# A change to a kernel

A Trainium2 kernel in Tile. Each change is traced through the code before it is run; then its result is given, and at the end why.

## The inputs

From the reference program:

~~~python
D_MODEL = 1024
BATCH = 1
SEQ = 512
DEPTH = 2
A_HEADS = 4
A_HEAD_DIM = 256
A_WIDTH = A_HEADS * A_HEAD_DIM
A_CHUNK = 64
CONV_WIDTH = 4
B_GROUPS = 4
B_GROUP_DIM = 256
B_WIDTH = B_GROUPS * B_GROUP_DIM
POOL_WINDOWS = (2, 4, 8, 16)
C_HEADS = 16
C_HEAD_DIM = 64
C_WIDTH = C_HEADS * C_HEAD_DIM
KV_RANK = 256
IDX_HEADS = 4
IDX_DIM = 64
TOP_K_MAX = 256
Q_BLOCK = 128
NUM_BUCKETS = 32
MAX_DISTANCE = 128
EPS = 1e-6
N_EVEN = (DEPTH + 1) // 2
N_ODD = DEPTH // 2
EVEN_SPLITS = (A_WIDTH, A_WIDTH, A_WIDTH, A_WIDTH, A_WIDTH, 2 * A_HEADS, B_WIDTH, B_WIDTH)
EVEN_IN = sum(EVEN_SPLITS)
ODD_SPLITS = (C_WIDTH, KV_RANK, IDX_HEADS * IDX_DIM, IDX_DIM, IDX_HEADS, C_WIDTH)
ODD_IN = sum(ODD_SPLITS)
kernel_name = 'hybrid_mlstm_pool_dsa_gated'
_drawn_inputs = setup_inputs
def setup_inputs(seed: int = 0) -> dict:
    key = jax.random.key(seed)
    ks = jax.random.split(key, 20)
    nrm = jax.random.normal
    f32 = jnp.float32
    b_i = 0.1 * nrm(ks[4], (N_EVEN, A_HEADS), f32)
    b_f = jnp.linspace(3.0, 6.0, A_HEADS, dtype=f32)[None] + 0.1 * nrm(ks[5], (N_EVEN, A_HEADS), f32)
    return {
        'x': nrm(ks[0], (BATCH, SEQ, D_MODEL), f32),
        'e_norm': 1.0 + 0.02 * nrm(ks[1], (N_EVEN, D_MODEL), f32),
        'e_w_in': nrm(ks[2], (N_EVEN, D_MODEL, EVEN_IN), f32) * D_MODEL ** -0.5,
        'e_conv': nrm(ks[3], (N_EVEN, CONV_WIDTH, 2 * A_WIDTH), f32) * CONV_WIDTH ** -0.5,
        'e_b_if': jnp.concatenate([b_i, b_f], axis=-1),
        'e_g_head': 1.0 + 0.02 * nrm(ks[6], (N_EVEN, A_HEADS, A_HEAD_DIM), f32),
        'e_w_pool': nrm(ks[7], (N_EVEN, B_GROUPS, B_GROUP_DIM, B_GROUP_DIM), f32) * B_GROUP_DIM ** -0.5,
        'e_s_pool': 1.0 + 0.02 * nrm(ks[8], (N_EVEN, B_WIDTH), f32),
        'e_w_out': nrm(ks[9], (N_EVEN, A_WIDTH + B_WIDTH, D_MODEL), f32) * (A_WIDTH + B_WIDTH) ** -0.5,
        'o_norm': 1.0 + 0.02 * nrm(ks[10], (N_ODD, D_MODEL), f32),
        'o_w_in': nrm(ks[11], (N_ODD, D_MODEL, ODD_IN), f32) * D_MODEL ** -0.5,
        'o_g_kv': 1.0 + 0.02 * nrm(ks[12], (N_ODD, KV_RANK), f32),
        'o_w_uk': nrm(ks[13], (N_ODD, KV_RANK, C_WIDTH), f32) * KV_RANK ** -0.5,
        'o_w_uv': nrm(ks[14], (N_ODD, KV_RANK, C_WIDTH), f32) * KV_RANK ** -0.5,
        'o_g_q': 1.0 + 0.02 * nrm(ks[15], (N_ODD, C_HEAD_DIM), f32),
        'o_g_k': 1.0 + 0.02 * nrm(ks[16], (N_ODD, C_HEAD_DIM), f32),
        'o_w_out': nrm(ks[17], (N_ODD, C_WIDTH, D_MODEL), f32) * C_WIDTH ** -0.5,
        'rel_bias': 0.5 * nrm(ks[18], (NUM_BUCKETS, C_HEADS), f32),
    }
def setup_inputs(seed=0):
    import zlib
    import numpy as np
    out = dict(_drawn_inputs(seed))
    spreads = {}
    factors = {'e_norm': 2.727,
     'e_g_head': 5.667,
     'e_s_pool': 6.663,
     'o_norm': 5.295,
     'o_g_kv': 8.0,
     'o_g_q': 8.0,
     'o_g_k': 8.0}
    for name, (base, spread) in spreads.items():
        noise = np.random.default_rng([zlib.crc32(name.encode()), seed]).standard_normal(out[name].shape)
        drawn = base * np.exp(spread * noise) if base else spread * noise
        out[name] = __import__('jax').numpy.asarray(drawn.astype(out[name].dtype))
    for name, factor in factors.items():
        out[name] = (out[name] * factor).astype(out[name].dtype)
    return out
~~~

## The kernel

This version passes the check below.

~~~python
import math
from contextlib import ExitStack
from functools import partial
import concourse.bass as bass
import concourse.tile as tile
from concourse import mybir
from concourse._compat import with_exitstack
F32 = mybir.dt.float32
F32R = mybir.dt.float32r
AF = mybir.ActivationFunctionType
ALU = mybir.AluOpType
AX = mybir.AxisListType
S = 512
D = 1024
NT = 4
NK = 8
EPS = 1e-6
BIG = 1e30
MARK = -3e38
O_IDENT, O_TMASK, O_TRI, O_SMASK, O_RC = 0, 128, 256, 384, 512
N_CONST, N_KEEP = 528, 256
def shape_constants():
    import numpy as np
    c = np.zeros((128, N_CONST), np.float32)
    i = np.arange(128)
    c[:, O_IDENT:O_IDENT + 128] = np.eye(128)
    c[:, O_TRI:O_TRI + 128] = i[:, None] <= i[None, :]
    c[:, O_SMASK:O_SMASK + 128] = np.where(i[:, None] <= i[None, :], 0.0, BIG)
    c[:, O_TMASK:O_TMASK + 128] = np.where(i[:, None] >= i[None, :], 0.0, -BIG)
    c[:, O_RC:O_RC + 16] = 1.0 / np.arange(1, 17)
    dist = np.maximum(np.arange(384) - 127, 0)
    large = 16 + (np.log(np.maximum(dist, 1) / 16.0) / math.log(8.0) * 16).astype(np.int32)
    bucket = np.where(dist < 16, dist, np.minimum(large, 31))
    onehot = np.zeros((32, 384), np.float32)
    onehot[bucket, np.arange(384)] = 1.0
    return c, onehot
ORDER_B = ("U01 z00 U00 U10 u11 z01 W0 Z10 Z21 z11 u21 w1 Z20 U20 W2 z30 u30 u31 z31 W3")
ORDER_A = ("z0 E0 k0 Q0 O0 W0 R0 Q1 k1 W1 R1 E1 v2 Y0 O1 Q2 k2 W2 k3 V3 z1 R2 q3 W3 R3 Y1")
ORDER = ("i1 i2 C i3 s10 q0 z0 k0 z2 v0 s11 v1 Z1 K1 Q1 s12 s13 s20 s21 s22 a00 Z3 s30 s23 s31 K2 s32 a01 a02 a10 s33 a12 a03 q2 V2 k3 a20 a23 a21 a13 a11 Q3 V3 a22 a33 a31 a32 y32 y31 y0 a30 y33 y30 y1 y2")
@with_exitstack
def trunk(ctx: ExitStack, tc: tile.TileContext, a: dict, out: bass.AP):
    nc = tc.nc
    V, A, G, T = nc.vector, nc.scalar, nc.gpsimd, nc.tensor
    per = ctx.enter_context(tc.tile_pool(name="per", bufs=1))
    wp = ctx.enter_context(tc.tile_pool(name="wp", bufs=3))
    sm = ctx.enter_context(tc.tile_pool(name="sm", bufs=2))
    PSUM = bass.MemoryType.PSUM
    ps = {}
    ps_pools = ExitStack()
    def psum_pools(**banks):
        ps_pools.close()
        ps.clear()
        for n, b in banks.items():
            ps[n] = ps_pools.enter_context(tc.tile_pool(name="ps_" + n, bufs=b, space=PSUM))
    ctx.callback(ps_pools.close)
    psum_pools(bg=4, mm=4)
    def bank(n):
        return ps[n].tile([128, 512], F32, name=n)
    def mm():
        return bank("mm")
    dr = ctx.enter_context(tc.tile_pool(name="dr", bufs=1, space=bass.MemoryType.DRAM))
    def bg():
        return bank("bg" if "bg" in ps else "tr")
    cst = per.tile([128, N_KEEP], F32, name="cst")
    ident = cst[:, O_IDENT:O_IDENT + 128]
    tmask = cst[:, O_TMASK:O_TMASK + 128]
    def bcast_rows(name, n):
        t = per.tile([128, n], F32, name="b_" + name)
        src = a[name]
        nc.sync.dma_start(t, bass.AP(tensor=src.tensor, offset=src.offset, ap=[[0, 128], [1, n]]))
        return t
    def load_small(name, shape):
        t = per.tile(shape, F32, name="s_" + name)
        nc.sync.dma_start(t, a[name])
        return t
    y_pool = ExitStack()
    py = y_pool.enter_context(tc.tile_pool(name="py", bufs=1))
    nm = y_pool.enter_context(tc.tile_pool(name="nm", bufs=1))
    mhalf = per.tile([128, 16], F32, name="mhalf")
    V.memset(mhalf, -0.5)
    def sub_f32r(dst, src, h):
        V.tensor_tensor(dst, src, h.bitcast(F32), op=ALU.subtract)
    def split(h, l, src):
        A.copy(h, src)
        sub_f32r(l, src, h)
    def inv_rms(dst, ss, n, eps=EPS, more=None):
        if more is None:
            V.tensor_scalar(ss, ss, eps, None, op0=ALU.add)
        else:
            V.tensor_scalar(ss, ss, more, eps, op0=ALU.add, op1=ALU.add)
        G.tensor_tensor(dst, ss, mhalf[:, :n], op=ALU.pow)
    def run(order, **step):
        for w in order.split():
            low_engine[0] = V if w[0].isupper() else G
            step[w[0].lower()](*map(int, w[1:]))
    low_engine = [G]
    def wtile(shape, loads, queue=nc.sync):
        n = math.prod(shape)
        raw = wp.tile([128, 1024], F32, name="raw", bufs=3)
        wh = wp.tile([128, 1024], F32R, name="wh")
        wl = wp.tile([128, 1024], F32R, name="wl")
        def view(t):
            t = t[:, :n]
            if len(shape) == 2:
                t = t.rearrange("p (x y) -> p x y", x=shape[0])
            return t
        for sl, src in loads:
            queue.dma_start(view(raw)[:, sl[0], sl[1]], src)
        A.copy(wh[:, :n], raw[:, :n])
        low_engine[0].tensor_tensor(wl[:, :n], raw[:, :n], wh[:, :n].bitcast(F32), op=ALU.subtract)
        return view(wh), view(wl)
    ALL = slice(None)
    def wrows(w, r0, nk, c0, n):
        return w[r0:r0 + 128 * nk, c0:c0 + n].rearrange("(k p) c -> p k c", p=128)
    def wcols(cols, kk, queue=nc.sync):
        loads, off = [], 0
        for w, c0, m in cols:
            loads.append(((ALL, slice(off, off + m)), wrows(w, 128 * kk[0], len(kk), c0, m)))
            off += m
        return wtile([len(kk), off], loads, queue)
    def dense_tok(act, ks, cols, evac, groups=(range(NT),), share=False):
        n = sum(x[2] for x in cols)
        step = min(1024 // n, len(ks))
        ws = {}
        def part(t, k0, ps):
            kk = ks[k0:k0 + step]
            if k0 not in ws:
                ws[k0] = wcols(cols, kk)
            wh, wl = ws[k0]
            for j, k in enumerate(kk):
                ah, al = act(k)
                ts = slice(128 * t, 128 * t + 128)
                first, last = (k0 + j == 0), (k0 + j == len(ks) - 1)
                T.matmul(ps, ah[:, ts], wh[:, j], start=first, stop=False)
                T.matmul(ps, ah[:, ts], wl[:, j], start=False, stop=False)
                T.matmul(ps, al[:, ts], wh[:, j], start=False, stop=last)
        for tts in groups:
            if share:
                two = mm().rearrange("p (u c) -> p u c", u=2)
                for u, t in enumerate(tts):
                    for k0 in range(0, len(ks), step):
                        part(t, k0, two[:, u])
                evac(tts[0], two)
                continue
            acc = {t: mm() for t in tts}
            for k0 in range(0, len(ks), step):
                for t in tts:
                    part(t, k0, acc[t][:, :n])
                    if k0 + step >= len(ks):
                        evac(t, acc[t])
    def dense_ch(act, w, c0, evac, r0=0):
        ps = mm()
        part_ch(act, wtile([NK, 128], [((ALL, ALL), wrows(w, r0, NK, c0, 128))]), range(NK), ps)
        evac(ps)
    def part_ch(act, w, ks, ps):
        wh, wl = w
        for j, k in enumerate(ks):
            ah, al = act(k)
            T.matmul(ps, wh[:, j], ah, start=(k == 0), stop=False)
            T.matmul(ps, wh[:, j], al, start=False, stop=False)
            T.matmul(ps, wl[:, j], ah, start=False, stop=(k == NK - 1))
    def dense_ch4(act, w, hf, evac, alloc):
        acc = [alloc(c) for c in range(4)]
        for k0 in range(0, NK, 2):
            wh, wl = wtile([2, 512], [((ALL, ALL), wrows(w, 128 * k0, 2, 512 * hf, 512))])
            for c in range(4):
                cs = slice(128 * c, 128 * c + 128)
                part_ch(act, (wh[:, :, cs], wl[:, :, cs]), (k0, k0 + 1), acc[c])
                if k0 == NK - 2:
                    evac(4 * hf + c, acc[c])
    y_h = py.tile([128, 8, S], F32R, name="y_h")
    y_l = py.tile([128, 8, S], F32R, name="y_l")
    y = lambda k: (y_h[:, k], y_l[:, k])
    xT = py.tile([128, NK, S], F32, name="xT")
    xn_h = per.tile([128, NK, S], F32R, name="xn_h")
    xn_l = per.tile([128, NK, S], F32R, name="xn_l")
    xn = lambda k: (xn_h[:, k], xn_l[:, k])
    ones = nm.tile([128, 128], F32, name="ones")
    V.memset(ones, 1.0)
    ssum = nm.tile([128, S], F32, name="ssum")
    r4 = per.tile([128, NT], F32, name="r4")
    r16 = per.tile([128, NT], F32, name="r16")
    r_bc = per.tile([128, S], F32, name="r_bc")
    def scaled(h, l, k, g):
        A.activation(h, xT[:, k], AF.Copy, scale=g[:, k:k + 1])
        V.scalar_tensor_tensor(l, xT[:, k], g[:, k:k + 1], h.bitcast(F32), op0=ALU.mult, op1=ALU.subtract)
    def squares(k):
        if k == 0:
            A.activation(ssum, xT[:, k], AF.Square, scale=1.0 / 32)
            return
        sq = nm.tile([128, S], F32, name="sq", bufs=2)
        A.activation(sq, xT[:, k], AF.Square, scale=1.0 / 32)
        (V if k == NK - 1 else G).tensor_tensor(ssum, ssum, sq, op=ALU.add)
    def norm_factors():
        p = bg()
        for t in range(NT):
            sums = T.matmul(p[:, t:t + 1], ssum[:, 128 * t:128 * t + 128], ones[:, 0:1], start=True, stop=True)
        ss = sm.tile([128, NT], F32, name="n_ss")
        V.tensor_scalar(ss, p[:, 0:NT], EPS, None, op0=ALU.add)
        G.tensor_tensor(r4, ss, mhalf[:, :NT], op=ALU.pow)
        dg = nm.tile([128, NT, 128], F32, name="n_dg", tag="sq", bufs=2)
        V.tensor_tensor(dg, ident[:, None, :].to_broadcast([128, NT, 128]),
                        r4[:, :, None].to_broadcast([128, NT, 128]), op=ALU.mult)
        p = bg()
        T.matmul(p, ones, dg.rearrange("p t c -> p (t c)"), start=True, stop=True)
        A.copy(r_bc, p)
        return sums
    warm = nm.tile([128, S], mybir.dt.bfloat16, name="warm")
    G.memset(warm, 0.0)
    pw = bg()
    for _ in range(9):
        T.matmul(pw, warm[:, 0:128], warm, start=True, stop=True)
    e_g = nm.tile([128, NK], F32, name="e_g")
    v0_acc = [mm() for _ in range(NT)]
    u0_acc = [bg() for _ in range(2)]
    xv = a["xT"].rearrange("(k p) t -> p k t", p=128)
    def arrive(k):
        nc.sync.dma_start(xT[:, k], xv[:, k])
        if k == 0:
            nc.sync.dma_start(e_g, a["e_norm"])
        scaled(y_h[:, k], y_l[:, k], k, e_g)
        squares(k)
    arrive(0)
    for k in range(NK):
        low_engine[0] = V if k % 2 == 0 else G
        wh, wl = wcols([(a["e_w_in"], 2048, 256), (a["e_w_in"], 5120, 264)], [k], nc.scalar if k < 2 else nc.sync)
        wh, wl = wh[:, 0], wl[:, 0]
        for n in {0: (1,), 1: (2, 3)}.get(k, (k + 2,)):
            if n < NK:
                arrive(n)
        if k == 1:
            nc.sync.dma_start(cst, a["consts"][:, 0:N_KEEP])
        if k == NK - 3:
            norm_factors()
        ah, al = y(k)
        st, sp = k == 0, k == NK - 1
        for t in range(NT):
            ts = slice(128 * t, 128 * t + 128)
            T.matmul(v0_acc[t][:, :264], ah[:, ts], wh[:, :264], start=st, stop=False)
            T.matmul(v0_acc[t][:, :264], ah[:, ts], wl[:, :264], start=False, stop=False)
            T.matmul(v0_acc[t][:, :264], al[:, ts], wh[:, :264], start=False, stop=sp)
        for c in range(2):
            cs = slice(264 + 128 * c, 392 + 128 * c)
            T.matmul(u0_acc[c], wh[:, cs], ah, start=st, stop=False)
            T.matmul(u0_acc[c], wl[:, cs], ah, start=False, stop=False)
            T.matmul(u0_acc[c], wh[:, cs], al, start=False, stop=sp)
    def normalise():
        for k in range(NK):
            xs = nm.tile([128, S], F32, name="sq", bufs=2)
            V.scalar_tensor_tensor(xs, xT[:, k], e_g[:, k:k + 1], r_bc, op0=ALU.mult, op1=ALU.mult)
            A.copy(xn_h[:, k], xs)
            (V, G)[k % 2].tensor_tensor(xn_l[:, k], xs, xn_h[:, k].bitcast(F32), op=ALU.subtract)
    x_one = dr.tile([NK, 128, S], F32, name="x_one")
    lines = dr.tile([16, 384], F32, name="lines")
    def bias_lines(pool):
        rb = pool.tile([32, 16], F32, name="rb")
        rb31 = pool.tile([32, 16], F32, name="rb31")
        oneh = pool.tile([32, 384], F32, name="oneh")
        nc.sync.dma_start(rb, a["rel_bias"])
        nc.sync.dma_start(oneh, a["onehot"])
        src = a["rel_bias"]
        nc.sync.dma_start(rb31, bass.AP(tensor=src.tensor, offset=src.offset + 31 * 16, ap=[[0, 32], [1, 16]]))
        V.tensor_tensor(rb, rb, rb31, op=ALU.subtract)
        p = bg()
        T.matmul(p[0:16, 0:384], rb, oneh, start=True, stop=True)
        lsb = pool.tile([16, 384], F32, name="lsb")
        A.copy(lsb, p[0:16, 0:384])
        nc.scalar.dma_start(lines, lsb)
    w_in, w_out = a["e_w_in"], a["e_w_out"]
    with ExitStack() as l0:
        pv = l0.enter_context(tc.tile_pool(name="pv", bufs=1))
        cst0 = pv.tile([128, N_CONST - N_KEEP], F32, name="cst0")
        nc.sync.dma_start(cst0, a["consts"][:, N_KEEP:])
        rc = cst0[:, O_RC - N_KEEP:O_RC - N_KEEP + 16]
        tri = cst0[:, O_TRI - N_KEEP:O_TRI - N_KEEP + 128]
        smask = cst0[:, O_SMASK - N_KEEP:O_SMASK - N_KEEP + 128]
        bif = bcast_rows("e_b_if", 8)
        conv = load_small("conv", [128, 16, 4])
        spool = load_small("spool", [128, 8])
        v_h = pv.tile([128, NT, 2, 258], F32R, name="v_h")
        v_l = pv.tile([128, NT, 2, 258], F32R, name="v_l")
        zb4 = pv.tile([128, NT, 2, 2], F32, name="zb4")
        V.memset(zb4, 0.0)
        V.memset(zb4[:, :, :, 0], 1.0)
        A.copy(v_h[:, :, :, 256:258], zb4)
        V.memset(zb4[:, :, :, 0], 0.0)
        V.tensor_copy(v_l[:, :, :, 256:258], zb4)
        gt = pv.tile([128, NT, 8], F32, name="gt")
        a_tok = pv.tile([128, NT, 4], F32, name="a_tok")
        e_negm = pv.tile([128, NT, 4], F32, name="e_negm")
        m_line = dr.tile([4, S], F32, name="m_line")
        def tok_v(h):
            e = h % 2
            def ev(t, ps):
                split(v_h[:, t, e, 0:256], v_l[:, t, e, 0:256], ps[:, 0:256])
            dense_tok(xn, range(NK), [(w_in, 2048 + 256 * h, 256)], ev)
        def tok_v_raw(h, t, ps):
            r = r4[:, t:t + 1]
            A.activation(v_h[:, t, h, 0:256], ps[:, 0:256], AF.Copy, scale=r)
            V.scalar_tensor_tensor(v_l[:, t, h, 0:256], ps[:, 0:256], r, v_h[:, t, h, 0:256].bitcast(F32),
                                   op0=ALU.mult, op1=ALU.subtract)
        def v0_gates():
            for t, ps in enumerate(v0_acc):
                V.scalar_tensor_tensor(gt[:, t], ps[:, 256:264], r4[:, t:t + 1], bif, op0=ALU.mult, op1=ALU.add)
                tok_v_raw(0, t, ps)
        def gate_chain():
            with tc.tile_pool(name="pg", bufs=1) as pg:
                f = gt[:, :, 4:8]
                nf = pg.tile([128, NT, 4], F32, name="nf")
                lf = pg.tile([128, NT, 4], F32, name="lf")
                V.scalar_tensor_tensor(nf, f, -1.0, f, op0=ALU.mult, op1=ALU.min)
                A.activation(nf, nf, AF.Exp)
                A.activation(nf, nf, AF.Ln, bias=ones[:, 0:1])
                V.scalar_tensor_tensor(lf, f, 0.0, nf, op0=ALU.min, op1=ALU.subtract)
                pb = bg()
                T.matmul(pb[:, 0:16], tri, lf.rearrange("p t h -> p (t h)"), start=True, stop=True)
                T.matmul(pb[:, 16:32], ones, lf.rearrange("p t h -> p (t h)"), start=True, stop=True)
                b = pg.tile([128, 2, NT, 4], F32, name="b_cum")
                V.tensor_copy(b, pb[:, 0:32].rearrange("p (a t h) -> p a t h", a=2, t=NT))
                tot, b = b[:, 1], b[:, 0]
                for t in range(1, NT):
                    if t > 1:
                        V.tensor_tensor(tot[:, t - 1], tot[:, t - 1], tot[:, t - 2], op=ALU.add)
                    V.tensor_tensor(b[:, t], b[:, t], tot[:, t - 1], op=ALU.add)
                V.tensor_tensor(a_tok, gt[:, :, 0:4], b, op=ALU.subtract)
                pa = bg()
                for t in range(NT):
                    T.transpose(pa[0:4, 128 * t:128 * t + 128], a_tok[:, t], ident)
                a_row = pg.tile([4, S], F32, name="a_row")
                V.tensor_copy(a_row, pa[0:4, :])
                m_row = pg.tile([4, S], F32, name="m_row")
                V.tensor_tensor_scan(m_row, a_row, a_row, 0.0, ALU.max, ALU.max)
                nc.gpsimd.dma_start(m_line, m_row)
                pm = bg()
                for t in range(NT):
                    T.transpose(pm[:, 4 * t:4 * t + 4], m_row[:, 128 * t:128 * t + 128], ident[0:4, 0:4])
                V.tensor_tensor(b, b, pm[:, 0:16].rearrange("p (t h) -> p t h", t=NT), op=ALU.add)
                A.activation(e_negm, b, AF.Exp, scale=-1.0)
        v0_gates()
        normalise()
        low_engine[0] = V
        dense_tok(y, range(NK), [(w_in, 2304, 256)], lambda t, ps: tok_v_raw(1, t, ps))
        gate_chain()
        bias_lines(pv)
        with tc.tile_pool(name="p0b", bufs=2) as pb_:
            ub = [pb_.tile([128, 16 + S], F32, name=f"ub{i}", bufs=1) for i in range(2)]
            for i in range(2):
                V.memset(ub[i][:, 0:16], 0.0)
            pl, sz = {}, {}
            def pool_u(g, c):
                win = 2 << g
                if g not in pl:
                    pl[g] = tuple(pb_.tile([128, 2, S], F32R, name=n) for n in ("pl_h", "pl_l"))
                pl_h, pl_l = pl[g]
                u = ub[c]
                def ev(ps):
                    if g == 0:
                        V.tensor_tensor(u[:, 16:], ps, r_bc, op=ALU.mult)
                    else:
                        A.copy(u[:, 16:], ps)
                    s, d = u, 1
                    while d < win:
                        s2 = pb_.tile([128, 16 + S], F32, name="ws", bufs=3)
                        G.tensor_tensor(s2[:, 2 * d - 1:], s[:, 2 * d - 1:], s[:, d - 1:16 + S - d], op=ALU.add)
                        s, d = s2, 2 * d
                    pt = pb_.tile([128, S], F32, name="pl")
                    V.scalar_tensor_tensor(pt, s[:, 16:], 1.0 / win, u[:, 16:], op0=ALU.mult, op1=ALU.subtract)
                    n = win - 1
                    tmp = pb_.tile([128, 16], F32, name="pfix")
                    G.tensor_tensor(tmp[:, :n], s[:, 16:16 + n], rc[:, :n], op=ALU.mult)
                    G.tensor_tensor(pt[:, :n], tmp[:, :n], u[:, 16:16 + n], op=ALU.subtract)
                    split(pl_h[:, c], pl_l[:, c], pt)
                if g == 0:
                    ev(u0_acc[c])
                else:
                    dense_ch(xn, w_in, 5128 + 256 * g + 128 * c, ev)
            def pool_z(g, c):
                if g not in sz:
                    sz[g] = pb_.tile([128, 2, S], F32, name="sz")
                dense_ch(xn, w_in, 6152 + 256 * g + 128 * c,
                         lambda ps: A.activation(sz[g][:, c], ps, AF.Silu))
            def pool_w(g):
                pl_h, pl_l = pl[g]
                wh, wl = wtile([2, 256], [((ALL, ALL), a["e_w_pool"][g].rearrange("(k p) c -> p k c", p=128))])
                for c in range(2):
                    p = bg()
                    cs = slice(128 * c, 128 * c + 128)
                    for k in range(2):
                        T.matmul(p, wh[:, k, cs], pl_h[:, k], start=(k == 0), stop=False)
                        T.matmul(p, wh[:, k, cs], pl_l[:, k], start=False, stop=False)
                        T.matmul(p, wl[:, k, cs], pl_h[:, k], start=False, stop=(k == 1))
                    yb = pb_.tile([128, S], F32, name="yb")
                    V.scalar_tensor_tensor(yb, p, spool[:, 2 * g + c:2 * g + c + 1], sz[g][:, c],
                                           op0=ALU.mult, op1=ALU.mult)
                    split(y_h[:, 2 * g + c], y_l[:, 2 * g + c], yb)
            run(ORDER_B, u=pool_u, z=pool_z, w=pool_w)
        with ExitStack() as la:
            p0 = la.enter_context(tc.tile_pool(name="p0a", bufs=1))
            t0 = la.enter_context(tc.tile_pool(name="t0a", bufs=2))
            gz, so, qT, kT, W = {}, {}, {}, {}, {}
            def tok_o(pr):
                so[pr] = p0.tile([128, NT, 512], F32, name="so")
                dense_tok(xn, range(NK), [(w_in, 3072 + 512 * pr, 512)],
                          lambda t, ps: A.activation(so[pr][:, t], ps, AF.Sigmoid))
            def tok_z(pr):
                gz[pr] = p0.tile([128, NT, 512], F32, name="gz")
                gh = p0.tile([128, 512], F32, name="gh")
                src = a["e_g_head"]
                nc.sync.dma_start(gh, bass.AP(tensor=src.tensor, offset=src.offset + 512 * pr, ap=[[0, 128], [1, 512]]))
                def ev(t, ps):
                    A.activation(gz[pr][:, t], ps, AF.Silu)
                    G.tensor_tensor(gz[pr][:, t], gz[pr][:, t], gh, op=ALU.mult)
                dense_tok(xn, range(NK), [(w_in, 4096 + 512 * pr, 512)], ev)
            def conv_proj(is_k, h):
                th = p0.tile([128, 2, S], F32R, name="k_h" if is_k else "q_h")
                tl = p0.tile([128, 2, S], F32R, name="k_l" if is_k else "q_l")
                for c in range(2):
                    ch = 1024 * is_k + 256 * h + 128 * c
                    def ev(ps):
                        w = conv[:, ch // 128]
                        u = t0.tile([128, S], F32, name="cv", tag="cv")
                        A.activation(u, ps, AF.Copy, scale=w[:, 3:4])
                        for j in (1, 2, 3):
                            V.scalar_tensor_tensor(u[:, j:], ps[:, :S - j], w[:, 3 - j:4 - j], u[:, j:],
                                                   op0=ALU.mult, op1=ALU.add)
                        A.activation(u, u, AF.Silu)
                        split(th[:, c], tl[:, c], u)
                    dense_ch(xn, w_in, ch, ev)
                return th, tl
            def weights(h):
                (qh, ql), (kh, kl) = qT[h], kT[h]
                mb = t0.tile([128, S], F32, name="mb", bufs=1)
                nc.sync.dma_start(mb, bass.AP(tensor=m_line.tensor, offset=m_line.offset + S * h, ap=[[0, 128], [1, S]]))
                md = t0.tile([128, NT, 128], F32, name="md", bufs=1)
                V.tensor_tensor(md, mb.rearrange("p (t s) -> p t s", t=NT),
                                smask[:, None, :].to_broadcast([128, NT, 128]), op=ALU.add)
                es = []
                for j in range(NT):
                    n = S - 128 * j
                    e = t0.tile([128, n], F32, name=f"e{j}", bufs=1)
                    es.append(e)
                    bias = a_tok[:, j, h:h + 1]
                    A.activation(e[:, 0:128], md[:, j], AF.Exp, scale=-1.0, bias=bias)
                    if n > 128:
                        A.activation(e[:, 128:], mb[:, 128 * j + 128:], AF.Exp, scale=-1.0, bias=bias)
                W[h] = []
                for j in range(NT):
                    n = S - 128 * j
                    m = max(n, 256)
                    lo = S - m
                    p = bg()
                    ks = slice(128 * j, 128 * j + 128)
                    for c in range(2):
                        T.matmul(p[:, lo:], kh[:, c, ks], qh[:, c, lo:], start=(c == 0), stop=False)
                        T.matmul(p[:, lo:], kh[:, c, ks], ql[:, c, lo:], start=False, stop=False)
                        T.matmul(p[:, lo:], kl[:, c, ks], qh[:, c, lo:], start=False, stop=(c == 1))
                    w = es[j]
                    V.scalar_tensor_tensor(w, p[:, S - n:], 1.0 / 16, w, op0=ALU.mult, op1=ALU.mult)
                    wh = t0.tile([128, n], F32R, name=f"w{j}h", bufs=1)
                    wl = t0.tile([128, n], F32R, name=f"w{j}l", bufs=1)
                    split(wh, wl, w)
                    W[h].append((wh, wl))
            def readout(h):
                pr, e = divmod(h, 2)
                cs = slice(256 * e, 256 * e + 256)
                ss = t0.tile([128, NT], F32, name="h_ss")
                for t in range(NT):
                    p = bg()
                    for j in range(t + 1):
                        ts = slice(128 * (t - j), 128 * (t - j) + 128)
                        wh, wl = W[h][j]
                        T.matmul(p[:, 0:258], wh[:, ts], v_h[:, j, e], start=(j == 0), stop=False)
                        T.matmul(p[:, 0:258], wh[:, ts], v_l[:, j, e], start=False, stop=False)
                        T.matmul(p[:, 0:258], wl[:, ts], v_h[:, j, e], start=False, stop=(j == t))
                    den = t0.tile([128, 1], F32, name="den")
                    V.tensor_scalar(den, p[:, 256:257], -1.0, e_negm[:, t, h:h + 1], op0=ALU.mult, op1=ALU.max)
                    V.tensor_scalar(den, p[:, 256:257], den, None, op0=ALU.max)
                    V.reciprocal(den, den)
                    o = so[pr][:, t, cs]
                    V.scalar_tensor_tensor(o, p[:, 0:256], den, o, op0=ALU.mult, op1=ALU.mult)
                    sq = t0.tile([128, 256], F32, name="h_sq", tag="cv")
                    A.activation(sq, o, AF.Square, scale=1.0 / 16, accum_out=ss[:, t:t + 1])
                r = t0.tile([128, NT], F32, name="h_r")
                inv_rms(r, ss, NT)
                for t in range(NT):
                    o = so[pr][:, t, cs]
                    V.scalar_tensor_tensor(o, o, r[:, t:t + 1], gz[pr][:, t, cs], op0=ALU.mult, op1=ALU.mult)
            def e_out_b(hf):
                for c in range(4 * hf, 4 * hf + 4):
                    dense_ch(y, w_out, 128 * c, lambda ps: V.tensor_tensor(xT[:, c], ps, xT[:, c], op=ALU.add), 1024)
            def ya_transpose(pr):
                for c in range(4):
                    p = bg()
                    for t in range(NT):
                        T.transpose(p[:, 128 * t:128 * t + 128], so[pr][:, t, 128 * c:128 * c + 128], ident)
                    split(y_h[:, 4 * pr + c], y_l[:, 4 * pr + c], p)
            def q_conv(h):
                qT[h] = conv_proj(0, h)
            def k_conv(h):
                kT[h] = conv_proj(1, h)
            run(ORDER_A, q=q_conv, k=k_conv, v=tok_v, o=tok_o, z=tok_z, e=e_out_b, w=weights, r=readout, y=ya_transpose)
    low_engine[0] = G
    o_g = nm.tile([128, NK], F32, name="o_g")
    nc.sync.dma_start(o_g, a["o_norm"])
    def next_x(c, ps):
        V.tensor_tensor(xT[:, c], ps, xT[:, c], op=ALU.add)
        nc.sync.dma_start(x_one[c], xT[:, c])
        scaled(xn_h[:, c], xn_l[:, c], c, o_g)
        squares(c)
    dense_ch4(y, w_out, 0, next_x, lambda c: mm())
    for c in range(4, NK):
        dense_ch(y, w_out, 128 * c, lambda ps: next_x(c, ps))
    sums = norm_factors()
    V.tensor_scalar(r16, r4, 1.0 / 16, None, op0=ALU.mult)
    y_pool.close()
    w_in, w_out = a["o_w_in"], a["o_w_out"]
    w_uk, w_uv = a["o_w_uk"], a["o_w_uv"]
    psum_pools(mm=3, qk=1, tr=2, po=1)
    GR = ((0, 1), (2, 3))
    p2 = ctx.enter_context(tc.tile_pool(name="p2", bufs=1))
    zy = p2.tile([128, 8, S], F32, name="zy")
    p1 = ctx.enter_context(tc.tile_pool(name="p1", bufs=1))
    t1 = ctx.enter_context(tc.tile_pool(name="t1", bufs=2))
    gkv = bcast_rows("o_g_kv", 256)
    gq = load_small("gq", [128, 1])
    gk = load_small("gk", [128, 1])
    qi_h, qi_l = (p1.tile([128, 2, S], F32R, name=n, tag=n, bufs=2) for n in ("aq_h", "aq_l"))
    ki_h, ki_l = (p2.tile([128, S], F32R, name=n, tag=n, bufs=3) for n in ("ak_h", "ak_l"))
    wi = p1.tile([128, NT, 4], F32, name="wi")
    idx_acc, idx_tr = {}, {}
    def idx_part(t, k0):
        kk = range(k0, min(k0 + 3, NK))
        if k0 not in idx_w:
            idx_w[k0] = wcols([(w_in, 1280, 324)], kk)
        wh, wl = idx_w[k0]
        ps, ts = idx_acc[t][:, :324], slice(128 * t, 128 * t + 128)
        for j, k in enumerate(kk):
            T.matmul(ps, xn_h[:, k, ts], wh[:, j], start=(k == 0), stop=False)
            T.matmul(ps, xn_h[:, k, ts], wl[:, j], start=False, stop=False)
            T.matmul(ps, xn_l[:, k, ts], wh[:, j], start=False, stop=(k == NK - 1))
    def idx_evac(t):
        ps = idx_acc[t]
        qk = t1.tile([128, 6, 64], F32, name="qk_tok", tag="cb")
        r = r4[:, t:t + 1]
        A.activation(qk[:, 0:5], ps[:, 0:320].rearrange("p (h c) -> p h c", h=5), AF.Copy, scale=r)
        A.copy(qk[:, 5], qk[:, 4])
        A.activation(wi[:, t], ps[:, 320:324], AF.Copy, scale=r16[:, t:t + 1])
        p = bg()[:, 0:384].rearrange("p (c t) -> p c t", c=3)
        for c in range(3):
            idx_tr[t] = T.transpose(p[:, c], qk[:, 2 * c:2 * c + 2], ident)
        ts = slice(128 * t, 128 * t + 128)
        split(qi_h[:, :, ts], qi_l[:, :, ts], p[:, 0:2])
        split(ki_h[:, ts], ki_l[:, ts], p[:, 2])
    low_engine[0] = G
    idx_w = {}
    for t in range(NT):
        idx_acc[t] = mm()
        for k0 in (0, 3, 6):
            behind = {(1, 0): sums, (1, 6): idx_tr.get(0), (2, 3): idx_tr.get(1), (3, 3): idx_tr.get(2)}.get((t, k0))
            with tc.issue_after(behind.ins) if behind else ExitStack():
                idx_part(t, k0)
        idx_evac(t)
    ckv_h = p1.tile([128, 2, S], F32R, name="ckv_h")
    ckv_l = p1.tile([128, 2, S], F32R, name="ckv_l")
    def ev_ckv(t, ps):
        sq = t1.tile([128, 2, 256], F32, name="c_sq", tag="q_sq", bufs=1)
        cn = t1.tile([128, 2, 256], F32, name="c_n", tag="q_n")
        ss = t1.tile([128, 2], F32, name="c_ss")
        r = t1.tile([128, 2], F32, name="c_r")
        for u in range(2):
            A.activation(sq[:, u], ps[:, u], AF.Square, scale=r16[:, t + u:t + u + 1], accum_out=ss[:, u:u + 1])
        inv_rms(r, ss, 2)
        G.tensor_tensor(r, r, r4[:, t:t + 2], op=ALU.mult)
        for u in range(2):
            V.scalar_tensor_tensor(cn[:, u], ps[:, u], r[:, u:u + 1], gkv, op0=ALU.mult, op1=ALU.mult)
        p = bg().rearrange("p (c t) -> p c t", c=2)
        for c in range(2):
            for u in range(2):
                T.transpose(p[:, c, 128 * u:128 * u + 128], cn[:, u, 128 * c:128 * c + 128], ident)
        ts = slice(128 * t, 128 * t + 256)
        split(ckv_h[:, :, ts], ckv_l[:, :, ts], p)
    def ckv_proj():
        dense_tok(xn, range(NK), [(w_in, 1024, 256)], ev_ckv, GR, True)
    def together(steps):
        last = steps[0]()
        for step in steps[1:]:
            with tc.high_priority():
                ins = step()
            tc.add_manual_dep(ins.ins, last.ins.name, mybir.DependencyInfo(
                mybir.DependencyClass.NoSync, mybir.DependencyReason.DATA), reason="together")
            last = ins
    def head_pairs(q, k, n):
        for p0 in (0,) if n <= 256 else (0, 1):
            two = ps["qk"].tile([128, 2, 512], F32, name="qk")
            prs = (0, 1) if n <= 256 else (p0,)
            p = [two[:, :, 256 * (pr - p0):256 * (pr - p0) + n] for pr in prs]
            rows = (slice(0, 64), slice(64, 128))
            together([partial(T.matmul, dst[:, e], q(es, j, pr), k(es, j, pr), start=(j == 0), stop=(j == 2))
                      for pr, dst in zip(prs, p) for j in range(3) for e, es in enumerate(rows)])
            yield from p
    near = {0: tmask}
    far = {}
    sel = {}
    def scores(i):
        n = 128 * (i + 1)
        qs = slice(128 * i, 128 * i + 128)
        acc = sel[i] = (p2 if i == 3 else p1).tile([128, n], F32, name=f"sel{i}")
        G.memset(acc[:, :n - 128], 0.0)
        G.tensor_copy(acc[:, n - 128:], tmask)
        pairs = head_pairs(lambda e, j, pr: (qi_h, qi_h, qi_l)[j][e, pr, qs],
                           lambda e, j, pr: (ki_h, ki_l, ki_h)[j][e, :n], n)
        for h in range(4):
            if h % 2 == 0:
                pair = next(pairs)
            p = pair[:, h % 2]
            rl = t1.tile([128, 512], F32, name="relu", tag="cb")
            A.activation(rl[:, :n], p[:, :n], AF.Relu)
            V.scalar_tensor_tensor(acc, rl[:, :n], wi[:, i, h:h + 1], acc, op0=ALU.mult, op1=ALU.add)
    def select(i, part):
        acc = sel[i]
        for _ in range(4):
            m8 = t1.tile([128, 8], F32, name="m8")
            V.max(m8, acc)
            V.match_replace(acc, m8, acc, MARK)
        if part < 3:
            return
        near[i], lo = acc[:, -256:], 128 * (i - 1)
        if i == 3:
            near[i] = p2.tile([128, 256], F32, name="near")
        V.tensor_scalar(near[i], acc[:, lo:], MARK, -BIG, op0=ALU.not_equal, op1=ALU.mult)
        if lo:
            V.tensor_scalar(acc[:, :lo], acc[:, :lo], MARK, -BIG, op0=ALU.not_equal, op1=ALU.mult)
            far[i] = acc[:, :lo]
        if i == 3:
            twin = p2.tile([128, 512], F32, name="twin")
            G.tensor_copy(twin[:, :lo], far[i])
            sel[i] = (acc, twin)
    Q = {}
    def head_norm(dst_h, dst_l, gain, unit, factor=None):
        def ev(t, ps):
            src = ps.rearrange("p u (h c) -> p (u h) c", h=4)
            sq = t1.tile([128, 8, 64], F32, name="q_sq", tag="q_sq", bufs=1)
            if factor is None:
                A.activation(sq, src, AF.Square, scale=unit)
            else:
                for u in range(2):
                    us = slice(4 * u, 4 * u + 4)
                    A.activation(sq[:, us], src[:, us], AF.Square, scale=factor[:, t + u:t + u + 1])
            ss = t1.tile([128, 8], F32, name="q_ss")
            V.tensor_reduce(ss, sq, axis=AX.X, op=ALU.add)
            r = t1.tile([128, 2, 4], F32, name="q_r")
            inv_rms(r.rearrange("p u h -> p (u h)"), ss, 8, EPS * 64 * unit * unit)
            if factor is not None:
                G.tensor_tensor(r, r, factor[:, t:t + 2, None].to_broadcast([128, 2, 4]), op=ALU.mult)
            qn = t1.tile([128, 8, 64], F32, name="q_n", tag="q_n")
            V.tensor_tensor(qn, src, r.rearrange("p u h -> p (u h)")[:, :, None].to_broadcast([128, 8, 64]), op=ALU.mult)
            p = bg().rearrange("p (c t) -> p c t", c=2)
            for c in range(2):
                for u in range(2):
                    T.transpose(p[:, c, 128 * u:128 * u + 128], qn[:, 4 * u + 2 * c:4 * u + 2 * c + 2], ident)
            ts = slice(128 * t, 128 * t + 256)
            A.activation(dst_h[:, :, ts], p, AF.Copy, scale=gain)
            V.scalar_tensor_tensor(dst_l[:, :, ts], p, gain, dst_h[:, :, ts].bitcast(F32),
                                   op0=ALU.mult, op1=ALU.subtract)
        return ev
    ck = lambda k: (ckv_h[:, k], ckv_l[:, k])
    def pair_tiles(name, shape, dt):
        pool, bufs = (p1, 2) if name[:2] == "aq" else (p2, 2 if name == "abias" else 3)
        return pool.tile(shape, dt, name=name, tag=name, bufs=bufs)
    def q_proj(c):
        q_h, q_l = (pair_tiles(n, [128, 2, S], F32R) for n in ("aq_h", "aq_l"))
        dense_tok(xn, range(NK), [(w_in, 256 * c, 256)], head_norm(q_h, q_l, gq, 1.0, r4), GR, True)
        bias = pair_tiles("abias", [128, 4, 256], F32)
        ap = lines[4 * c]
        nc.sync.dma_start(bias, bass.AP(tensor=ap.tensor, offset=ap.offset, ap=[[1, 128], [384, 4], [1, 256]]))
        Q.setdefault(c, {}).update(q=(q_h, q_l), bias=bias)
    def k_proj(c):
        k_h, k_l = (pair_tiles(n, [128, 2, S], F32R) for n in ("ak_h", "ak_l"))
        dense_tok(ck, range(2), [(w_uk, 256 * c, 256)], head_norm(k_h, k_l, gk, 0.125), GR, True)
        Q.setdefault(c, {}).update(k=(k_h, k_l))
    def v_proj(c):
        v_h, v_l = (pair_tiles(n, [128, NT, 256], F32R) for n in ("av_h", "av_l"))
        dense_tok(ck, range(2), [(w_uv, 256 * c, 256)],
                  lambda t, ps: split(v_h[:, t:t + 2], v_l[:, t:t + 2], ps), GR, True)
        Q.setdefault(c, {}).update(v=(v_h, v_l))
    def z_proj(c):
        for j in range(2 * c, 2 * c + 2):
            def ev(ps):
                V.tensor_tensor(zy[:, j], ps, r_bc, op=ALU.mult)
                A.activation(zy[:, j], zy[:, j], AF.Silu)
            dense_ch(xn, w_in, 1604 + 128 * j, ev)
    def attend(c, i):
        (q_h, q_l), (k_h, k_l), (v_h, v_l) = Q[c]["q"], Q[c]["k"], Q[c]["v"]
        bias = Q[c]["bias"]
        n = 128 * (i + 1)
        nn = max(n, 256)
        qs = slice(128 * i, 128 * i + 128)
        lo = max(n - 256, 0)
        pairs = head_pairs(lambda e, j, pr: (q_h, q_h, q_l)[j][e, pr, qs],
                           lambda e, j, pr: (k_h, k_l, k_h)[j][e, pr, :nn], nn)
        for pr, pq in enumerate(pairs):
            probs = []
            for e in range(2):
                hd = 2 * pr + e
                p = pq[:, e]
                if i == 3:
                    cb = sel[i][e]
                else:
                    cb = t1.tile([128, 384], F32, name="cb", tag="cb")
                    if lo:
                        G.tensor_copy(cb[:, :lo], far[i])
                rev = bias[:, hd, n - lo - 1:n - lo]
                rev = bass.AP(tensor=rev.tensor, offset=rev.offset, ap=[rev.ap[0], [-1, n - lo]])
                G.tensor_tensor(cb[:, lo:n], near[i], rev, op=ALU.add)
                lg = p2.tile([128, 512], F32, name="lg", tag="lg", bufs=6)
                st = t1.tile([128, 4], F32, name="st", bufs=4)
                V.tensor_tensor_reduce(out=lg[:, :n], in0=p[:, :n], in1=cb[:, :n], scale=-1.0, scalar=3e38,
                                       op0=ALU.add, op1=ALU.min, accum_out=st[:, 0:1])
                A.activation(lg[:, :n], lg[:, :n], AF.Exp, scale=-1.0, bias=st[:, 0:1], accum_out=st[:, 1:2])
                V.reciprocal(st[:, 2:3], st[:, 1:2])
                A.activation(lg[:, :n], lg[:, :n], AF.Copy, scale=st[:, 2:3])
                probs.append(lg)
            po = bank("po")
            for s0 in range(0, i + 1, 2):
                ss = range(s0, min(s0 + 2, i + 1))
                p = bank("tr")
                for s in ss:
                    for e in range(2):
                        T.transpose(p[:, 256 * (s - s0) + 128 * e:256 * (s - s0) + 128 * e + 128],
                                    probs[e][:, 128 * s:128 * s + 128], ident)
                m = 256 * len(ss)
                pt_h = p2.tile([128, 512], F32R, name="pt_h", bufs=2)
                pt_l = p2.tile([128, 512], F32R, name="pt_l", bufs=2)
                split(pt_h[:, :m], pt_l[:, :m], p[:, :m])
                for s in ss:
                    cs = slice(128 * pr, 128 * pr + 128)
                    ps = slice(256 * (s - s0), 256 * (s - s0) + 256)
                    T.matmul(po[:, :256], v_h[:, s, cs], pt_h[:, ps], start=(s == 0), stop=False)
                    T.matmul(po[:, :256], v_l[:, s, cs], pt_h[:, ps], start=False, stop=False)
                    T.matmul(po[:, :256], v_h[:, s, cs], pt_l[:, ps], start=False, stop=(s == i))
            for e in range(2):
                es = slice(64 * e, 64 * e + 64)
                y = zy[es, 2 * c + pr, qs]
                V.tensor_tensor(y, po[es, 128 * e:128 * e + 128], y, op=ALU.mult)
    def y_split(c, i=None):
        cs, qs = slice(2 * c, 2 * c + 2), ALL if i is None else slice(128 * i, 128 * i + 128)
        split(xn_h[:, cs, qs], xn_l[:, cs, qs], zy[:, cs, qs])
    step = dict(i=scores, c=ckv_proj, q=q_proj, k=k_proj, v=v_proj, z=z_proj, s=select, a=attend, y=y_split)
    run(ORDER, **step)
    def store(c, ps):
        o = p2.tile([128, 512], F32, name="o_sb", tag="lg", bufs=6)
        nc.sync.dma_start(o, x_one[c])
        V.tensor_tensor(o, ps, o, op=ALU.add)
        nc.scalar.dma_start(out[128 * c:128 * c + 128], o)
    for hf in range(2):
        two = ps["qk"].tile([128, 2, 512], F32, name="qk")
        dense_ch4(xn, w_out, hf, store, lambda c: two[:, c // 2] if c % 2 else mm())
def layout(inputs):
    import numpy as np
    f = lambda n: np.ascontiguousarray(np.asarray(inputs[n]))
    r = {"rel_bias": f("rel_bias"), "xT": np.ascontiguousarray(f("x")[0].T)}
    for n in ("e_norm", "o_norm"):
        r[n] = np.ascontiguousarray(f(n)[0].reshape(8, 128).T)
    for n in ("e_w_in", "e_b_if", "e_g_head", "e_w_pool", "e_w_out",
              "o_w_in", "o_g_kv", "o_w_uk", "o_w_uv", "o_w_out"):
        r[n] = np.ascontiguousarray(f(n)[0])
    r["conv"] = np.ascontiguousarray(f("e_conv")[0].reshape(4, 16, 128).transpose(2, 1, 0))
    r["spool"] = np.ascontiguousarray(f("e_s_pool")[0].reshape(8, 128).T)
    for n, m in (("gq", "o_g_q"), ("gk", "o_g_k")):
        g = f(m)[0]
        r[n] = np.ascontiguousarray(np.concatenate([g, g])[:, None])
    r["consts"], r["onehot"] = shape_constants()
    return r
def kernel(**inputs):
    import concourse.bacc as _bacc
    from concourse.bass_utils import run_bass_kernel_spmd as _run
    nc = _bacc.Bacc("TRN2", target_bir_lowering=False, num_devices=1)
    host = layout(inputs)
    arrays, aps = {}, {}
    for name, arr in host.items():
        arrays[f"in_{name}_dram"] = arr
        aps[name] = nc.dram_tensor(f"in_{name}_dram", arr.shape, mybir.dt.from_np(arr.dtype),
                                   kind="ExternalInput").ap()
    out = nc.dram_tensor("out_0_dram", (D, S), F32, kind="ExternalOutput").ap()
    with tile.TileContext(nc, schedule_with_timeline_sim=True) as tc:
        trunk(tc, aps, out)
    r = _run(nc, [arrays], core_ids=[0])
    return r.results[0]["out_0_dram"].T[None]
~~~

## The check

Each version is built for the chip and then run in the instruction-level simulator with its race detector on. The run must end, and the outputs must be finite and agree with the reference within bounds. A version can fail by a data race, a semaphore race, a deadlock, NaN or inf, wrong values, a read of memory that it has not written, or a refusal by the build. The simulator fills memory that was never written with NaN and refuses most reads of bytes that still belong to an earlier tile. Tile gives a tile its slot at its first write; tiles of one tag take their slots in the order in which the code first writes them, while other ready work may be reordered; a deadlock over slots is found when the kernel is built.

## Change 1, to the kernel above

~~~diff
--- before.py
+++ after.py
@@ -36,7 +36,7 @@
     return c, onehot
 ORDER_B = ("U01 z00 U00 U10 u11 z01 W0 Z10 Z21 z11 u21 w1 Z20 U20 W2 z30 u30 u31 z31 W3")
 ORDER_A = ("z0 E0 k0 Q0 O0 W0 R0 Q1 k1 W1 R1 E1 v2 Y0 O1 Q2 k2 W2 k3 V3 z1 R2 q3 W3 R3 Y1")
-ORDER = ("i1 i2 C i3 s10 q0 z0 k0 z2 v0 s11 v1 Z1 K1 Q1 s12 s13 s20 s21 s22 a00 Z3 s30 s23 s31 K2 s32 a01 a02 a10 s33 a12 a03 q2 V2 k3 a20 a23 a21 a13 a11 Q3 V3 a22 a33 a31 a32 y32 y31 y0 a30 y33 y30 y1 y2")
+ORDER = ("i1 i2 C i3 s10 s11 q0 z0 k0 v0 s12 s13 s20 a00 z2 K1 Q1 s21 s22 a01 v1 s23 s30 s31 K2 s32 a02 a10 Z1 s33 a12 a03 q2 V2 k3 a20 a23 a21 a13 a11 Z3 Q3 V3 a22 a33 a31 a32 y32 y31 y0 a30 y33 y30 y1 y2")
 @with_exitstack
 def trunk(ctx: ExitStack, tc: tile.TileContext, a: dict, out: bass.AP):
     nc = tc.nc
@@ -510,12 +510,12 @@
     dense_ch4(y, w_out, 0, next_x, lambda c: mm())
     for c in range(4, NK):
         dense_ch(y, w_out, 128 * c, lambda ps: next_x(c, ps))
+    psum_pools(mm=3, qk=1, tr=2, po=1)
     sums = norm_factors()
     V.tensor_scalar(r16, r4, 1.0 / 16, None, op0=ALU.mult)
     y_pool.close()
     w_in, w_out = a["o_w_in"], a["o_w_out"]
     w_uk, w_uv = a["o_w_uk"], a["o_w_uv"]
-    psum_pools(mm=3, qk=1, tr=2, po=1)
     GR = ((0, 1), (2, 3))
     p2 = ctx.enter_context(tc.tile_pool(name="p2", bufs=1))
     zy = p2.tile([128, 8, S], F32, name="zy")
~~~

### Trace

1. Hunks.
 - Hunk 1 replaces `ORDER`. `s11`, `s12`, `s13`, `s20` and `a00` come earlier; `v1` comes after `a01`; `z2` moves behind `a00`; `Z1` moves from before `K1` to after `a10`; `Z3` moves to just before `Q3`. Touched: tags `aq_*`, `ak_*`, `av_*`, `abias`, `cb`, `lg`, the tiles `sel1..3`, `near`, and the slices of `zy`.
 - Hunk 2 puts `psum_pools(mm=3, qk=1, tr=2, po=1)` before `sums = norm_factors()`; it touches the two PSUM tiles of that function.

2. Hunk 2, banks. The new set takes mm 3, qk 2 (a [128, 2, 512] F32 tile is 4 KiB per partition), tr 2, po 1: 8 banks of 8. Does `norm_factors` still find a pool? `bg()` is `bank("bg" if "bg" in ps else "tr")`; `ps` was cleared and refilled, so it gives `tr`, with 2 buffers for the two calls. The first tile is read by `V.tensor_scalar(ss, p[:, 0:NT], ...)`, the second by `A.copy(r_bc, p)`, and neither needs a third. `ones`, `ssum` and `n_dg` lie in `nm`, which `y_pool.close()` still closes afterwards. The accumulators read by `next_x` came from the old `mm` and all their readers are traced before the close, so the new tiles wait for their releases. `sums` is still the last column matmul. This hunk closes.

3. Hunk 1, selection. Is each mask made before use? `a00` uses `near[0]`, which is `tmask`. `s13` precedes `a01`; `s23` precedes `a02` and `a12`; `s33` precedes `a03`, so `sel[3]` is a pair by then. Parts 0, 1, 2, 3 appear once each, in order, for every i. `a13`, `a11` and the later ones follow. Closed.

4. Rotation of the tagged tiles.
 - `aq_*`, 2 buffers: qi, q0, Q1 (takes qi's slot, last read in `i3`), q2 (takes q0's, last read in `a03`, before it), Q3 (takes Q1's; `a10 a12 a13 a11` all precede).
 - `ak_*`, 3 buffers: ki, k0, K1, K2 (takes ki's), k3 (takes k0's, after `a03`).
 - `av_*`, 3 buffers: v0, v1, V2, V3 (takes v0's, long after `a03`).
 - `abias`, 2 buffers: q2 takes q0's after `a03`; Q3 takes Q1's after `a11`.
 No allocation waits for a reader written after it, so no slot cycle arises here.

5. Are projections present before each attend? Group 0: `q0 k0 v0` before `a00`. Group 1: `K1 Q1 v1` before `a10`. Group 2: `K2 q2 V2` before `a20`. Group 3: `k3 Q3 V3` before `a33`. All dictionary lookups succeed, so tracing does not stop there.

6. Who writes the gate before attend multiplies it? The end of `attend` has `y = zy[es, 2 * c + pr, qs]` and `V.tensor_tensor(y, po[es, 128 * e:128 * e + 128], y, op=ALU.mult)`, a read and a write of `zy`. The only earlier producer is `z_proj(c)`, with `j in range(2 * c, 2 * c + 2)`.
 - c=0: `z0` writes zy[:, 0:2] before `a00`.
 - c=2: `z2` writes zy[:, 4:6] before `a20`.
 - c=3: `Z3` writes zy[:, 6:8] before `a33`.
 - c=1: the new text reads `a02 a10 Z1 s33`. `a10` reads zy[0:64, 2, 0:128] and zy[64:128, 2, 0:128], then the same at index 3. `Z1`, the writer of indices 2 and 3, is written afterwards. The old string had `Z1` ahead of `a10`.

7. Can scheduling rescue this? Dependencies follow the written order: `Z1`'s write to zy[:, 2] comes after `a10`'s read, so it is a write-after-read edge that keeps `Z1` behind. Only `z0` and `z2` have written `zy` by then, on other indices.

8. What do those bytes hold? `p2` is opened after `y_pool.close()`, and `zy` (16 KiB per partition) is its first tile. The freed space held `y_h`, `y_l`, `xT` and the `nm` tiles, so zy[:, 2:4] most likely lies on bytes of an earlier tile such as `y_h`; otherwise the bytes were never written. The simulator refuses a read of the former; the latter it fills with NaN, and reading them is a read of memory that was not written, which fails the check too.

9. A later consequence: `Z1` would overwrite the first 128 tokens' products at indices 2 and 3 with the plain gate. That would give wrong values in `y30`-style splits' input for group 1, but it comes after the bad read.

10. Forecast. Hunk 2 and the tag rotations close. The fault certain on every schedule is `a10` reading zy[:, 2:4] before `Z1` writes it; the refused read is met before the wrong product or any NaN reaches the output.

Verdict before the run: it reads memory that it has not written, or goes out of bounds (chance of passing: 2 in 100).

### Result

The version read memory that it had not written, or went out of bounds.

~~~text
RuntimeError: Attempt to read data for sbuf tensor zy_3887 (id: 498) accessed memory that's potentially conflicting with
  - y_h_81 (line 171, id: 8)
~~~

## Trying a fix

Steps 6 and 8 found this: tensor zy_3887 (id 498) is `zy`, which `a10` reads at indices 2 and 3 ahead of `Z1`; the conflicting owner, y_h_81 (id 8, line 171), is the old `y_h`. The repair places `Z1` directly before `a10`.

~~~diff
--- before.py
+++ after.py
@@ -37,5 +37,5 @@
 ORDER_B = ("U01 z00 U00 U10 u11 z01 W0 Z10 Z21 z11 u21 w1 Z20 U20 W2 z30 u30 u31 z31 W3")
 ORDER_A = ("z0 E0 k0 Q0 O0 W0 R0 Q1 k1 W1 R1 E1 v2 Y0 O1 Q2 k2 W2 k3 V3 z1 R2 q3 W3 R3 Y1")
-ORDER = ("i1 i2 C i3 s10 s11 q0 z0 k0 v0 s12 s13 s20 a00 z2 K1 Q1 s21 s22 a01 v1 s23 s30 s31 K2 s32 a02 a10 Z1 s33 a12 a03 q2 V2 k3 a20 a23 a21 a13 a11 Z3 Q3 V3 a22 a33 a31 a32 y32 y31 y0 a30 y33 y30 y1 y2")
+ORDER = ("i1 i2 C i3 s10 s11 q0 z0 k0 v0 s12 s13 s20 a00 z2 K1 Q1 s21 s22 a01 v1 s23 s30 s31 K2 s32 a02 Z1 a10 s33 a12 a03 q2 V2 k3 a20 a23 a21 a13 a11 Z3 Q3 V3 a22 a33 a31 a32 y32 y31 y0 a30 y33 y30 y1 y2")
 @with_exitstack
 def trunk(ctx: ExitStack, tc: tile.TileContext, a: dict, out: bass.AP):
~~~

`Z1` now fills zy indices 2 and 3 before any attend of group 1 multiplies them; groups 0, 2 and 3 already had their gates first, and every `y` step still follows its attends and all readers of `xn`. The patch adds no tile and no bytes. The remaining risk is a fault hidden behind this read, in the new PSUM pool order or a scheduling deadlock over slots; both look closed by the written order. Chance of passing: 88 in 100.

The patched version passed the check.

The run confirms that `Z1` ahead of `a10` removes the refused read; the patched version was not run on a chip. The patch cures the fault and gives up only the chance to write `Z1` behind `a10`. Hunk 2 was not tested alone. The forecast's "all readers of `xn`" is false: the closing `dense_ch4(xn, w_out, hf, ...)` reads `xn` after the `y` steps.

## Why change 1 failed

The rule that decides the case is that a gate must be written before the in-place product that consumes it. It comes from the end of `attend`; the refusal comes from the message. Before the change, `Z1` stood ahead of `K1` and so ahead of every attend of group 1.

By the code, a chip would be harmed too (not run): `a10` would multiply stale bytes, and `Z1` would then replace the 128-token products with the bare gate.

The trace in hindsight. Step 6 decided it, with step 8 naming `y_h` as the likely earlier owner, which the message confirms. Step 7 is false in "Only `z0` and `z2` have written `zy` by then": `a00`, `a01` and `a02` also wrote it, at indices 0 and 1. Indices 2 and 3 are still unwritten, so the finding stands. Step 9 is false in "`y30`-style splits' input for group 1": `y30` is `y_split(3, 0)`, and group 1 is split by `y1`. The overwrite that step 9 names follows from the code, but no run shows it, and the patched version does not have it. The result settles step 8's doubt between earlier-tile bytes and NaN. Step 2 stands: the moved `psum_pools` line is kept in the patched version, which passed.

To carry over. When a schedule string is reordered, check for each `attend(c, i)` that `z_proj(c)` stands before it, because the product updates `zy` in place and a later gate write is ordered behind that read.
